# A change to a kernel

A Trainium2 kernel in raw Bass. Each change is traced through the code before it is run; then its result is given, and at the end why.

## The inputs

From the reference program:

~~~python
D_MODEL = 1024
BATCH = 1
SEQ = 256
DEPTH = 1
HEAD_DIM = 64
H_SB = 6
H_MOBA = 5
H_DSA = 5
W_SB = H_SB * HEAD_DIM
W_MOBA = H_MOBA * HEAD_DIM
W_DSA = H_DSA * HEAD_DIM
MOBA_BLOCK = 256
MOBA_TOPK = 3
MOBA_Q_CHUNK = 64
DSA_TOPK_MAX = 256
IDX_HEADS = 8
IDX_DIM = 64
Q_BLOCK = 128
D_FF = -(-8 * D_MODEL // (3 * 256)) * 256
N_BRANCH = 3
D_IN = 3 * W_SB + 3 * W_MOBA + 3 * W_DSA + IDX_HEADS * IDX_DIM + IDX_DIM + IDX_HEADS + N_BRANCH * D_MODEL
RMS_EPS = 1e-6
NEG_BIG = -1e30
ALIBI_HEADS = H_MOBA + H_DSA
kernel_name = "hybrid_sb_moba_dsa_adaln_sandwich"
_drawn_inputs = setup_inputs
def setup_inputs(seed: int = 0) -> dict:
    key = jax.random.key(seed)
    ks = jax.random.split(key, 16)
    nrm = lambda k, shape, s: jax.random.normal(k, shape, jnp.float32) * s
    L, D = DEPTH, D_MODEL
    return {
        "x": nrm(ks[0], (BATCH, SEQ, D), 1.0),
        "c": nrm(ks[1], (BATCH, D), 1.0),
        "w_ada": nrm(ks[2], (L, D, 6 * D), 0.5 * D ** -0.5),
        "b_ada": nrm(ks[3], (L, 6 * D), 0.01),
        "g_pre_mix": 1.0 + nrm(ks[4], (L, D), 0.02),
        "g_post_mix": 1.0 + nrm(ks[5], (L, D), 0.02),
        "w_in": nrm(ks[6], (L, D, D_IN), D ** -0.5),
        "b_gate": nrm(ks[7], (L, N_BRANCH * D), 0.01),
        "w_proj_sb": nrm(ks[8], (L, W_SB, D), W_SB ** -0.5),
        "w_proj_moba": nrm(ks[9], (L, W_MOBA, D), W_MOBA ** -0.5),
        "w_proj_dsa": nrm(ks[10], (L, W_DSA, D), W_DSA ** -0.5),
        "w_o": nrm(ks[11], (L, D, D), D ** -0.5),
        "g_pre_ffn": 1.0 + nrm(ks[12], (L, D), 0.02),
        "g_post_ffn": 1.0 + nrm(ks[13], (L, D), 0.02),
        "w_up": nrm(ks[14], (L, D, 2 * D_FF), D ** -0.5),
        "w_down": nrm(ks[15], (L, D_FF, D), D_FF ** -0.5),
    }
def setup_inputs(seed=0):
    import zlib
    import numpy as np
    out = dict(_drawn_inputs(seed))
    spreads = {}
    factors = {'b_ada': 2.875,
     'g_pre_mix': 2.873,
     'g_post_mix': 8.0,
     'b_gate': 21.505,
     'g_pre_ffn': 22.579,
     'g_post_ffn': 33.176}
    for name, (base, spread) in spreads.items():
        noise = np.random.default_rng([zlib.crc32(name.encode()), seed]).standard_normal(out[name].shape)
        drawn = base * np.exp(spread * noise) if base else spread * noise
        out[name] = __import__('jax').numpy.asarray(drawn.astype(out[name].dtype))
    for name, factor in factors.items():
        out[name] = (out[name] * factor).astype(out[name].dtype)
    return out
~~~

## The kernel

This version passes the check below. Parts that the changes do not touch are left out, as marked.

~~~python
from contextlib import ExitStack
import concourse.bass as bass
from concourse import mybir
F32 = mybir.dt.float32
F32R = mybir.dt.float32r
ALU = mybir.AluOpType
ACT = mybir.ActivationFunctionType
AX_X = mybir.AxisListType.X
P = 128
D = 1024
KC = D // P
S = 256
TT = S // P
HD = 64
H_SB, H_MB, H_DS, H_IX = 6, 5, 5, 8
W_SB, W_MB, W_DS, W_IX = H_SB * HD, H_MB * HD, H_DS * HD, H_IX * HD
FF = 2816
TOPK = min(256, S // 4)
EPS = 1e-6
SCALE = HD ** -0.5
MASKED = -1e30
TAKEN = -3e38
LOWEST = -3.4e38
SLOPES = [2.0 ** (-8.0 * (i + 1) / (H_MB + H_DS)) for i in range(H_MB + H_DS)]
CAUSAL = 3 * P
BANK = 512
# ... lines 27 to 29 left out
T_QIX, T_KIX, T_QMB, T_KMB, T_QSB, T_KSB, T_QDS, T_KDS = 0, 4, 5, 8, 11, 14, 17, 20
V_MB, V_SB, V_DS = 0, W_MB, W_MB + W_SB
GATE_BLOCKS = 3 * D // BANK
MIX_BLOCKS = [(O_KIX, HD + H_IX), (O_QIX, W_IX), (O_QMB, W_MB - HD), (O_KMB - HD, HD + W_MB), (O_VMB, W_MB),
              (O_QSB, W_SB), (O_KSB, W_SB), (O_VSB, W_SB), (O_QDS, W_DS - HD), (O_KDS - HD, HD + W_DS), (O_VDS, W_DS)]
MIX_BLOCKS += [(O_GATE + BANK * i, BANK) for i in range(GATE_BLOCKS)]
KEY_BLOCKS = (3, 9)
N_MIX = len(MIX_BLOCKS)
PROJ_COLS = 256
N_PROJ = D // PROJ_COLS
B_PROJ = N_MIX
B_WO = B_PROJ + N_PROJ
B_FFN = B_WO + 2
FSTEP = 2 * P
N_FFN = FF // FSTEP
def mix_units():
    units = []
    def features(b, tile, cols, base=0):
        for n, c in enumerate(range(0, cols, P)):
            units.append((b, "features", base + c, min(P, cols - c), tile + n))
    def tokens(b, what, base, cols, dest):
        for t in range(TT):
            units.append((b, what, base, cols, (t, dest)))
    def keys(b, tq, tk, cols):
        features(b, tk, cols - HD)
        units.append((b, "last head", cols - HD, P, (tk + cols // P, tq + cols // P)))
# ... lines 56 to 69 left out
UNITS = mix_units()
N_UNITS = len(UNITS)
FIRST_GATE = N_UNITS - 3 * D // P
UNITS_DONE = [max(n for n, u in enumerate(UNITS) if u[0] == b) + 1 for b in range(N_MIX)]
PROJ_DONE = [N_UNITS + 2 * (i + 1) for i in range(N_PROJ)]
WO_DONE = [PROJ_DONE[-1] + 4, PROJ_DONE[-1] + 6]
BLOCK_DONE = UNITS_DONE + PROJ_DONE + WO_DONE
def y_done(t, n):
    return PROJ_DONE[-1] + 3 * t + 2 + n
O_CHUNK = {"mb": [3, 3, 4, 4, 7], "sb": [0, 0, 1, 1, 2, 2], "ds": [5, 5, 6, 6, 8]}
N_OCH = 9
FULL_OCH = 7
BRANCH_CHUNKS = {"sb": [0, 1, 2], "mb": [3, 4, 7], "ds": [5, 6, 8]}
HEADS = [("mb", h, T_QMB, T_KMB, V_MB) for h in range(H_MB)]
HEADS += [("sb", h, T_QSB, T_KSB, V_SB) for h in range(H_SB)]
HEADS += [("ds", h, T_QDS, T_KDS, V_DS) for h in range(H_DS)]
N_HEADS = len(HEADS)
HEAD_START = 13
HEAD_EVERY = 2
SCORES_AT = {HEAD_START + HEAD_EVERY * n: n for n in range(N_HEADS)}
EXP_AT = {u + 1: n for u, n in SCORES_AT.items()}
NORM_AT = {u + 2: n for u, n in SCORES_AT.items()}
SECOND_AT = {u + 3: n for u, n in SCORES_AT.items()}
PAIRS = [(n, n + 1) for n in range(N_HEADS - 1) if HEADS[n][0] == HEADS[n + 1][0] and HEADS[n][1] % 2 == 0]
OUTPUT_AT = {}
# ... lines 95 to 99 left out
TOGETHER_AT = {u: (n, n + 1) if (n, n + 1) in PAIRS else (n,) for u, n in SCORES_AT.items() if (n - 1, n) not in PAIRS}
LOGITS_AT = {5 + h: h for h in range(H_IX)}
LOGIT_PAIR_AT = {5 + 2 * j: j for j in range(H_IX // 2)}
TOPK_ROUNDS = TOPK // 8
ROUND_AT = {25 + r: r for r in range(TOPK_ROUNDS)}
N_SOFT = H_MB + H_DS
SOFT_NO = {n: i for i, n in enumerate(n for n in range(N_HEADS) if HEADS[n][0] != "sb")}
SB_FIRST = H_MB
SB_NO = {n: i for i, n in enumerate(n for n in range(N_HEADS) if HEADS[n][0] == "sb")}
def z_place(n):
    branch, h = HEADS[n][0:2]
    if branch == "mb":
        return 2 + n % 2
    if branch == "sb":
        return 2 + h % 4
    return (5, 4, 2, 3, 2)[h]
Z_BEFORE = {n: max([m for m in range(n) if z_place(m) == z_place(n)], default=None) for n in range(N_HEADS)}
def softs_before(n):
    return sum(1 for m in SOFT_NO if m < n)
def pieces_at():
    plan = {}
    for b in range(N_MIX):
        us = [n for n, u in enumerate(UNITS) if u[0] == b]
        for q in range(4):
            plan.setdefault(us[q * len(us) // 4], []).append((b + 1, q))
    return plan
PIECES_AT = pieces_at()
ADA_COLS = 4 * BANK
ADA_UNIT = [2, 4, 6, 9, 12, 15, 18, 22, 25, 28, 31, 34, 37, 40, 43, 46]
ADA_AT = {u: n for n, u in enumerate(ADA_UNIT)}
SUM_AT = {ADA_UNIT[g * KC - 1] + 2: g for g in (1, 2)}
TURN_AT = {u + 1: g for u, g in SUM_AT.items()}
COLUMNS_AT = {u + 1: g for u, g in TURN_AT.items()}
MERGE_PIECES = [[(1, q) for q in range(4)]]
MERGE_PIECES += [[(f // 2 + 2, 0), (f // 2 + 2, 1)] if f % 2 else [(f // 2 + 1, 2), (f // 2 + 1, 3)] for f in range(1, KC - 1)]
MERGE_PIECES += [[(KC // 2 + 1, q) for q in range(4)]]
VEC_GATE, VEC_ADA, VEC_PRE_MIX, VEC_POST_MIX, VEC_PRE_FFN, VEC_POST_FFN, VEC_END = (
    0, 3 * KC, 9 * KC, 10 * KC, 11 * KC, 12 * KC, 13 * KC)
SIGMOID_FROM = max(EXP_AT) + 4
EARLY_GATES = SIGMOID_FROM - FIRST_GATE
SIGMOID_BATCHES = 3
def raw_uses():
    uses = [("ada", u) for u in range(2)]
    uses += [("block", b) for b in range(B_FFN)]
    return uses
RAW = raw_uses()
N_RAW = len(RAW)
LOADS = {b: 1 for b in range(B_FFN)}
LOADS.update({b: 7 for b in range(B_PROJ, B_WO)})
LOADS.update({b: 2 for b in KEY_BLOCKS})
def raw_arrivals():
    count, out = [0, 0], []
    for r, (kind, b) in enumerate(RAW):
        count[r % 2] += 16 * (1 if kind == "ada" else LOADS[b])
        out.append(count[r % 2])
    return out, count
RAW_ARRIVED, RAW_COUNT = raw_arrivals()
RAW_OF_BLOCK = {b: r for r, (kind, b) in enumerate(RAW) if kind == "block"}
def decoder_layer(nc, x, c, w_ada, b_ada, g_pre_mix, g_post_mix, w_in, b_gate, w_proj_sb,
                  w_proj_moba, w_proj_dsa, w_o, g_pre_ffn, g_post_ffn, w_up, w_down, out):
    ctx = ExitStack()
    with ctx:
        def sb(name, shape, dt=F32, scope=ctx):
            return scope.enter_context(nc.sbuf_tensor(name, shape, dt))
        def sem(name):
            return ctx.enter_context(nc.semaphore(name))
# ... lines 166 to 175 left out
        h32 = xn[:, :, :].rearrange("p t (k n) -> p (t k) n", n=S)
        ident = sb("ident", [P, P])
        ccol = sb("ccol", [P, KC])
        csil = sb("csil", [P, KC])
        crep = sb("crep", [P, KC, 32])
        col = [sb(f"col{g}", [P, 16]) for g in range(3)]
        ssq = sb("ssq", [P, 8, 2])
        var, root_, rinv = (sb(name, [P, 8]) for name in ("var", "root", "rinv"))
        warm = sb("warm", [P, 1])
        qscale = sb("qscale", [P, 6])
        mix = ExitStack()
        v = sb("v", [P, TT, D], scope=mix)
        qk = sb("qk", [P, 3 * KC, S], scope=mix)
        gates = qk
        ohi = sb("ohi", [P, N_OCH, S], F32R, scope=mix)
        olo = sb("olo", [P, FULL_OCH, S], F32R, scope=mix)
        acc = sb("acc", [P, ADA_COLS], scope=mix)
        mrow = sb("mrow", [P, BANK], scope=mix)
        wix = sb("wix", [P, TT, H_IX], scope=mix)
        dist = sb("dist", [P, CAUSAL], scope=mix)
        dsel = sb("dsel", [P, CAUSAL], scope=mix)
        tri = sb("tri", [P, P], scope=mix)
        neg1 = sb("neg1", [P, P], scope=mix)
        vec_rows = sb("vec_rows", [VEC_END, P], scope=mix)
        vecs = sb("vecs", [P, VEC_END], scope=mix)
        score = sb("score", [P, CAUSAL], scope=mix)
        work = sb("work", [P, CAUSAL], scope=mix)
        wixt = work[0:HD + H_IX, 0:S]
        top8 = sb("top8", [P, TT, 8], scope=mix)
        bufa = [sb(f"bufa{i}", [P, CAUSAL], scope=mix) for i in range(2)]
        bufp = [sb(f"bufp{i}", [P, CAUSAL], scope=mix) for i in range(2)]
        buft = [sb(f"buft{i}", [P, CAUSAL], scope=mix) for i in range(2)]
        smax = sb("smax", [P, 2, TT], scope=mix)
        ssum = sb("ssum", [P, 2, TT], scope=mix)
        gp = [[b[:, 0:S] for b in bufs] for bufs in ((bufa[0], bufa[1], bufp[0]), (bufp[1], buft[0], buft[1]))]
        mix.close()
        start = ExitStack()
        ada_end = [sb(f"ada_end{i}", [P, KC * BANK], scope=start) for i in range(2)]
# ... lines 214 to 224 left out
        psum = ctx.enter_context(nc.psum_tensor("psum", [P, 8, BANK], F32))
        bank = [psum[:, i, :] for i in range(8)]
        B_UNIT, B_Z, B_T, B_O, B_ADA = 0, 2, 4, 6, 7
        B_Y = ((6, 0), (4, 6))
        B_TURNED = (2, 4)
        B_UP = ((2, 3), (0, 1))
# ... lines 231 to 244 left out
        c_ready = sem("c_ready")
        act_step, dve_step = sem("act_step"), sem("dve_step")
        ss_ready, var_ready, sqrt_ready, xn_ready = sem("ss_ready"), sem("var_ready"), sem("sqrt_ready"), sem("xn_ready")
        x_turned, h_act, h_dve, h_hi, h_lo = sem("x_turned"), sem("h_act"), sem("h_dve"), sem("h_hi"), sem("h_lo")
        wix_turned, wix_ready, dve_scaled = sem("wix_turned"), sem("wix_ready"), sem("dve_scaled")
        col_ready = sem("col_ready")
        gain_out, gain_in = [None, sem("gain_out1"), sem("gain_out2")], [None, sem("gain_in1"), sem("gain_in2")]
        vec_in, vec_turned, vec_ready = sem("vec_in"), sem("vec_turned"), sem("vec_ready")
        logits, relu_ready, score_added, score_masked = (sem("logits"), sem("relu_ready"), sem("score_added"),
                                                        sem("score_masked"))
        z_ready, max_ready, exp_ready, p_ready = sem("z_ready"), sem("max_ready"), sem("exp_ready"), sem("p_ready")
        p_turned, pt_ready = sem("p_turned"), sem("pt_ready")
        ln_ready, sp_ready, sp_masked, sums, a_ready, a_masked = (sem("ln_ready"), sem("sp_ready"), sem("sp_masked"),
# ... lines 258 to 273 left out
        def turned(c):
            return bank[(2, 3, 4, 6)[c % 4]][:, S * (c // 4):S * (c // 4 + 1)]
        def block_view(buf, b):
            if b < N_MIX:
                n = MIX_BLOCKS[b][1]
                return buf[:, 0:KC * n].rearrange("p (k n) -> p k n", n=n)
            if b < B_WO:
                return buf[:, 0:N_OCH * PROJ_COLS].rearrange("p (k n) -> p k n", n=PROJ_COLS)
            if b < B_FFN:
                return buf[:, :].rearrange("p (k n) -> p k n", n=D)
            return buf[:, :].rearrange("p (k n) -> p k n", n=BANK)
        def block_parts(b):
            every = slice(None)
            if b == 1:
                return [(P, every, slice(P * q, P * (q + 1))) for q in range(4)]
            if b < N_MIX or b >= B_FFN:
                return [(P, slice(2 * q, 2 * q + 2), every) for q in range(4)]
            if b < B_WO:
                return [(P, slice(0, 3), every), (P, slice(3, 5), every), (P, slice(5, FULL_OCH), every),
                        (P, slice(FULL_OCH, N_OCH), every)]
            return [(P, slice(q, q + 1), every) for q in range(4)]
        gain_dram = nc.dram_tensor("gains", (3, D), F32).ap()
        GAIN_COLUMNS = [None, slice(0, KC), slice(KC, 2 * KC)]
        def hold(b):
            return BLOCK_DONE[b - 2] if b >= 2 else 0
# ... lines 299 to 381 left out
        def _(pool):
            pool.memset(ident[:, :], 0.0).then_inc(consts, 1)
            pool.memset(tri[:, :], -1.0).then_inc(consts, 1)
            pool.memset(neg1[:, :], -1.0).then_inc(consts, 1)
            pool.iota(bufa[0][:, 0:P].bitcast(mybir.dt.int32), pattern=[[1, P]], base=0, channel_multiplier=-1).then_inc(consts, 1)
            pool.iota(bufa[0][:, P:CAUSAL].bitcast(mybir.dt.int32), pattern=[[1, 2 * P]], base=-P, channel_multiplier=-1).then_inc(consts, 1)
            pool.wait_ge(consts, 5)
            pool.affine_select(out=ident[:, :], in_=ident[:, :], compare_op=ALU.not_equal, fill=1.0,
                               base=0, pattern=[[-1, P]], channel_multiplier=1).then_inc(consts, 1)
            pool.affine_select(out=tri[:, :], in_=tri[:, :], compare_op=ALU.is_ge, fill=0.0,
# ... lines 392 to 397 left out
            def load_part(n):
                if n == 0:
                    pool.wait_ge(h_lo, 4)
                else:
                    pool.wait_ge(acc_done, n)
                pool.dma_start(ada_part, ada_dram[:, n % KC, ADA_COLS * (1 + n // KC):ADA_COLS * (2 + n // KC)]).then_inc(part_in, 16)
            def store_gain(g):
                pool.wait_ge(col_ready, g + 1)
                pool.dma_start(gain_dram[g, :].rearrange("(k p) -> p k", p=P), col[g][:, GAIN_COLUMNS[g]],
                               allow_slow_non_contiguous=True).then_inc(gain_out[g], 16)
            def load_gain(g):
                pool.wait_ge(gain_out[g], 16)
                pool.dma_start(gb[g][:, :], gain_dram[g:g + 1, :].to_broadcast([P, D])).then_inc(gain_in[g], 16)
            load_part(0)
            for u in range(N_UNITS):
                if u == max(LOGITS_AT):
                    pool.wait_ge(score_added, TT * H_IX)
                    for c0 in (0, 2 * P):
# ... lines 416 to 429 left out
                        pool.affine_select(out=bufp[n % 2][:, c0:c0 + P], in_=bufp[n % 2][:, c0:c0 + P], compare_op=ALU.is_gt, fill=0.0,
                                           base=0, pattern=[[1, P]], channel_multiplier=-1).then_inc(sp_masked, 1)
                if u in ADA_AT:
                    n = ADA_AT[u]
                    if n + 1 < 2 * KC:
                        load_part(n + 1)
                if u == max(min(COLUMNS_AT) + 1, ADA_UNIT[KC] + 1):
                    store_gain(1)
            store_gain(2)
            pool.wait_ge(o_lo, N_HEADS)
            load_gain(1)
            def merge_lo(f):
                pool.wait_ge(m_hi, f + 1)
                pool.tensor_tensor(hlo[:, f, :], h32[:, f, :], hhi[:, f, :].bitcast(F32), ALU.subtract).then_inc(m_lo, 1)
            for f in range(KC):
# ... lines 445 to 447 left out
                pool.wait_ge(gated, 3 * (f + 1))
                pool.wait_ge(pool_step, f + 1)
                pool.tensor_tensor(h32[:, f, :], g[0], g[2], ALU.add).then_inc(merged, 1)
                if f:
                    merge_lo(f - 1)
            merge_lo(KC - 1)
            load_gain(2)
        @block.scalar
        def _(act):
            steps = [0]
            def then(ins):
                steps[0] += 1
                ins.then_inc(act_step, 1)
                act.wait_ge(act_step, steps[0])
            def cut_hi(b, q):
                if q == 0:
                    r = RAW_OF_BLOCK[b]
                    act.wait_ge(raw_in[r % 2], RAW_ARRIVED[r])
                    if b >= 2:
                        act.wait_ge(units, hold(b))
                r = RAW_OF_BLOCK[b]
                p, chunks, cols = block_parts(b)[q]
                act.activation(block_view(whi[b % 2], b)[0:p, chunks, cols], block_view(raw[r % 2], b)[0:p, chunks, cols],
                               ACT.Copy).then_inc(w_hi, 1)
            def square_sum(j, n, src, squares):
                act.activation(squares, src, ACT.Square, accum_out=ssq[:, j, n:n + 1]).then_inc(ss_ready, 1)
            def root(j):
                act.wait_ge(var_ready, j + 1)
                act.activation(root_[:, j:j + 1], var[:, j:j + 1], ACT.Sqrt).then_inc(sqrt_ready, 1)
            def load_roots():
                act.activation(warm[:, :], csil[:, 0:1], ACT.Sqrt, scale=0.0, bias=1.0)
            def modulate(t):
                j = TT + t
                act.wait_ge(x_turned, 2 * j + 1)
                act.wait_ge(col_ready, 3)
                for c in range(4):
                    ins = act.activation(hx[:, t, c, :], bank[B_TURNED[t]][:, P * c:P * (c + 1)], ACT.Identity,
                                         bias=col[1][:, 8 + c:9 + c], scale=col[2][:, c:c + 1])
                ins.then_inc(h_act, 1)
            def cut_h(t):
                j, tokens = TT + t, slice(P * t, P * (t + 1))
                for half, ready in enumerate((h_act, h_dve)):
                    act.wait_ge(ready, 4 + t + 1)
                    act.activation(hhi[:, 4 * half:4 * half + 4, tokens], hx[:, t, 4 * half:4 * half + 4, :],
                                   ACT.Copy).then_inc(h_hi, 1)
            def take_unit(u):
                b, what, c0, n, dest = UNITS[u]
                src = bank[B_UNIT + u % 2]
                act.wait_ge(units, u + 1)
                if what == "index keys and weights":
                    act.activation(qk[0:HD, dest, :], src[0:HD, 0:S], ACT.Copy)
                    act.activation(qk[HD:2 * HD, dest, :], src[0:HD, 0:S], ACT.Copy)
                    ins = act.activation(wixt[HD:n, :], src[HD:n, 0:S], ACT.Copy)
                elif what == "features":
                    scale = SCALE if T_QSB <= dest < T_KSB else 1.0
                    if T_QMB <= dest < T_KMB:
                        scale = qscale[0:n, dest - T_QMB:dest - T_QMB + 1]
                    elif T_QDS <= dest < T_KDS:
                        scale = qscale[0:n, 3 + dest - T_QDS:4 + dest - T_QDS]
                    ins = act.activation(qk[0:n, dest, :], src[0:n, 0:S], ACT.Copy, scale=scale)
                elif what == "last head":
                    for part, scale in enumerate((1.0, SCALE / SLOPES[8 + (dest[1] >= T_QDS)])):
                        ins = act.activation(qk[0:HD, dest[part], :], src[HD * part:HD * (part + 1), 0:S], ACT.Copy, scale=scale)
                elif what == "values":
                    ins = act.activation(v[:, dest[0], dest[1]:dest[1] + n], src[:, 0:n], ACT.Copy)
                else:
                    if u == FIRST_GATE:
                        act.wait_ge(vec_ready, 1)
                    ins = act.activation(gates[:, dest, :], src[:, 0:S], ACT.Sigmoid if u >= SIGMOID_FROM else ACT.Identity,
                                         bias=vecs[:, VEC_GATE + dest:VEC_GATE + dest + 1])
                ins.then_inc(unit_read, 1)
# ... lines 519 to 533 left out
            act.wait_ge(x_turned, 2 * TT)
            act.wait_ge(col_ready, 1)
            for pair in range(4):
                c = 2 * pair
                act.activation(h32[:, c, :], turned(c), ACT.Identity, bias=col[0][:, c:c + 1],
                               scale=col[0][:, 8 + c:9 + c]).then_inc(h_act, 1)
                act.wait_ge(h_act, pair + 1)
                act.wait_ge(h_dve, pair + 1)
                act.activation(hhi[:, 2 * pair:2 * pair + 2, :], h32[:, 2 * pair:2 * pair + 2, :], ACT.Copy).then_inc(h_hi, 1)
            for u in range(N_UNITS):
                for b, q in PIECES_AT.get(u, []):
# ... lines 545 to 578 left out
                if u in OUTPUT_AT:
                    heads = OUTPUT_AT[u]
                    parts, ch = HD * len(heads), O_CHUNK[HEADS[heads[0]][0]][HEADS[heads[0]][1]]
                    act.wait_ge(o_ready, heads[-1] + 1)
                    act.activation(ohi[0:parts, ch, :], bank[B_O][0:parts, 0:S], ACT.Copy).then_inc(o_hi, len(heads))
                if u in SECOND_AT:
                    n = SECOND_AT[u]
                    if n >= 2:
                        act.wait_ge(o_ready, n - 1)
                    if n in SB_NO:
                        act.wait_ge(sums, SB_NO[n] + 1)
                        act.activation(buft[n % 2][:, :], bank[z_place(n)][:, 0:CAUSAL], ACT.Exp).then_inc(a_ready, 1)
                    else:
                        act.wait_ge(p_turned, SOFT_NO[n] + 1)
                        act.activation(buft[n % 2][:, :], bank[B_T][:, 0:CAUSAL], ACT.Copy).then_inc(pt_ready, 1)
                if SIGMOID_FROM <= u < SIGMOID_FROM + SIGMOID_BATCHES:
                    i = u - SIGMOID_FROM
                    if i == 0:
                        act.wait_ge(unit_read, SIGMOID_FROM)
                    tiles = slice(EARLY_GATES * i // SIGMOID_BATCHES, EARLY_GATES * (i + 1) // SIGMOID_BATCHES)
                    act.activation(gates[:, tiles, :], gates[:, tiles, :], ACT.Sigmoid).then_inc(sig_ready, 1)
            for f in range(KC):
                for b, q in MERGE_PIECES[f]:
                    cut_hi(B_PROJ + b, q)
                act.wait_ge(merged, f + 1)
                act.wait_ge(units, N_UNITS)
                act.activation(hhi[:, f, :], h32[:, f, :], ACT.Copy).then_inc(m_hi, 1)
            load_roots()
            def cut_up_hi(i, slot, q, first=False):
                if q == 0:
                    act.wait_ge(raw_in[slot], RAW_COUNT[slot] + 16 * (i + 1 + slot))
                    if first:
                        act.wait_ge(units, BLOCK_DONE[B_WO + 1])
                    else:
                        act.wait_ge(up_done, 4 * (i - 1))
                act.activation(block_view(whi[slot], B_FFN)[:, 2 * q:2 * q + 2, :],
                               block_view(raw[slot], B_FFN)[:, 2 * q:2 * q + 2, :], ACT.Copy).then_inc(up_hi, 1)
            def cut_down_hi(i, slot, first=False):
                act.wait_ge(down_in[slot], 8 * (i + 1 + slot))
                if not first:
                    act.wait_ge(down_done, i - 1)
                act.activation(dhi[slot][:, :, :], draw[slot][:, :, :], ACT.Copy).then_inc(d_hi, 1)
            def norm_y(k, t):
                j = 2 + 2 * t if k == 0 else 6 + t
                for n in range(2):
                    if k == 0:
                        act.wait_ge(units, y_done(t, n))
                    else:
                        act.wait_ge(down_done, N_FFN - 2 + 2 * t + n + 1)
                    square_sum(j, n, bank[B_Y[k][t] + n][:, :], squares[n])
                    if k == 0 and t == 1 and n == 0:
                        modulate(0)
                root(j)
            def norm_new_x(t):
                for n in range(2):
                    act.wait_ge(x_new, 2 * t + n + 1)
                    square_sum(3 + 2 * t, n, xt[:, t, BANK * n:BANK * (n + 1)], squares[n])
                root(3 + 2 * t)
# ... lines 637 to 644 left out
            def silu_tile(i, slot, j, whole):
                if whole:
                    act.wait_ge(up_done, 2 * (j + 1))
                    src = bank[j][:, 0:S]
                else:
                    act.wait_ge(gate_summed, 2 * (i - 1) + j + 1)
                    src = fsil[slot][:, j, :]
                act.activation(fsil[slot][:, j, :], src, ACT.Silu).then_inc(silu_done, 1)
            def f_part(i, slot, j):
                act.wait_ge(f_ready, 2 * i + j + 1)
                act.activation(fhi[slot][:, j, :], fsil[slot][:, j, :], ACT.Copy).then_inc(f_hi, 1)
            def step(i, slot, first, last):
                if not last:
# ... lines 658 to 680 left out
        def _(dve):
            steps = [0]
            def then(ins):
                steps[0] += 1
                ins.then_inc(dve_step, 1)
                dve.wait_ge(dve_step, steps[0])
            def cut_lo(b, q):
                dve.wait_ge(w_hi, 4 * b + q + 1)
                r = RAW_OF_BLOCK[b]
                p, chunks, cols = block_parts(b)[q]
                if B_PROJ <= b < B_WO and q == 3:
                    p = HD
                    if b < B_PROJ + 2:
                        dve.memset(block_view(wlo[b % 2], b)[HD:P, chunks, cols].bitcast(F32), 0.0)
                dve.tensor_tensor(block_view(wlo[b % 2], b)[0:p, chunks, cols], block_view(raw[r % 2], b)[0:p, chunks, cols],
                                  block_view(whi[b % 2], b)[0:p, chunks, cols].bitcast(F32), ALU.subtract).then_inc(w_lo, 1)
            def inverse_root(j, meanwhile=lambda: None):
                v, r, t = var[:, j:j + 1], rinv[:, j:j + 1], root_[:, j:j + 1]
                dve.wait_ge(ss_ready, 2 * j + 1)
                then(dve.tensor_scalar(v, ssq[:, j, 0:1], 1.0 / D, EPS, ALU.mult, ALU.add))
                dve.wait_ge(ss_ready, 2 * j + 2)
                dve.scalar_tensor_tensor(v, ssq[:, j, 1:2], 1.0 / D, v, ALU.mult, ALU.add).then_inc(var_ready, 1)
                meanwhile()
                dve.wait_ge(sqrt_ready, j + 1)
                then(dve.reciprocal(r, t))
                then(dve.tensor_scalar(t, v, r, r, ALU.mult, ALU.mult))
                then(dve.tensor_scalar(t, t, -0.5, 1.5, ALU.mult, ALU.add))
                then(dve.tensor_scalar(r, r, t, None, ALU.mult))
            def spread_root(j, t):
                dve.tensor_scalar(diag[t], ident[:, :], rinv[:, j:j + 1], None, ALU.mult).then_inc(xn_ready, 1)
            def modulate(t):
                j = TT + t
                dve.wait_ge(x_turned, 2 * j + 2)
                for c in range(4, 8):
                    ins = dve.tensor_scalar(hx[:, t, c, :], bank[B_TURNED[t] + 1][:, P * (c - 4):P * (c - 3)], col[2][:, c:c + 1],
                                            col[1][:, 8 + c:9 + c], ALU.mult, ALU.add)
                ins.then_inc(h_dve, 1)
            def cut_h(t):
                j, tokens = TT + t, slice(P * t, P * (t + 1))
                for half in range(2):
                    dve.wait_ge(h_hi, 2 * j + half + 1)
                    dve.tensor_tensor(hlo[:, 4 * half:4 * half + 4, tokens], hx[:, t, 4 * half:4 * half + 4, :],
                                      hhi[:, 4 * half:4 * half + 4, tokens].bitcast(F32), ALU.subtract).then_inc(h_lo, 1)
# ... lines 724 to 739 left out
            def accumulate(n):
                k = n % KC
                dve.wait_ge(part_in, 16 * (n + 1))
                if n == 0:
                    ins = dve.tensor_scalar(acc[:, :], ada_part, csil[:, 0:1], None, ALU.mult)
                elif k == 0:
                    dve.wait_ge(summed, n // KC + 1)
                    ins = dve.tensor_scalar(acc[:, :], ada_part, csil[:, 0:1], None, ALU.mult)
                else:
                    dve.wait_ge(acc_done, n)
                    ins = dve.scalar_tensor_tensor(acc[:, :], ada_part, csil[:, k:k + 1], acc[:, :], ALU.mult, ALU.add)
                ins.then_inc(acc_done, 1)
            def rows(g):
                dve.wait_ge(summed, g + 1)
                dve.tensor_copy(mrow[:, :], bank[B_ADA][:, :]).then_inc(m_ready, 1)
            for i, (h, ds) in enumerate((h, ds) for ds in (0, 1) for h in (0, 2, 4)):
                for odd in range(2 if h < 4 else 1):
                    ins = dve.memset(qscale[HD * odd:HD * (odd + 1), i:i + 1], SCALE / SLOPES[2 * (h + odd) + ds])
            ins.then_inc(qscale_set, 1)
            dve.wait_ge(c_ready, 1)
            dve.tensor_copy(crep[:, :, :], csil[:, :, None].to_broadcast([P, KC, 32])).then_inc(c_ready, 1)
            for t in range(TT):
                inverse_root(t)
# ... lines 763 to 773 left out
            def odd_chunk(pair):
                c = 2 * pair + 1
                dve.tensor_scalar(h32[:, c, :], turned(c), col[0][:, 8 + c:9 + c], col[0][:, c:c + 1],
                                  ALU.mult, ALU.add).then_inc(h_dve, 1)
# ... lines 778 to 784 left out
            def reach(n):
                return dsel if HEADS[n][0] == "ds" else dist
            for u in range(N_UNITS):
# ... lines 788 to 821 left out
                if u in EXP_AT and EXP_AT[u] in SB_NO:
# ... lines 823 to 826 left out
                    if n >= 2:
                        if n - 2 in SB_NO:
                            dve.wait_ge(sums, SB_NO[n - 2] + 1)
                        else:
                            dve.wait_ge(p_turned, SOFT_NO[n - 2] + 1)
                    dve.scalar_tensor_tensor(bufp[n % 2][:, :], z, 0.0, bufa[n % 2][:, :], ALU.max, ALU.add).then_inc(sp_ready, 1)
                if u in SCORES_AT and SCORES_AT[u] in SOFT_NO:
                    n = SCORES_AT[u]
# ... lines 835 to 844 left out
                    then(ins)
                    dve.tensor_scalar(smax[:, n % 2, :], smax[:, n % 2, :], -slope, None, ALU.mult).then_inc(max_ready, 1)
                if u in ROUND_AT:
                    r = ROUND_AT[u]
# ... lines 849 to 869 left out
            def merge_tile(f):
                if f == 0:
                    dve.wait_ge(sig_ready, SIGMOID_BATCHES)
                    dve.wait_ge(unit_read, N_UNITS)
                dve.wait_ge(units, N_UNITS + f + 1)
                if f >= 2:
                    dve.wait_ge(merged, f - 1)
                for br in range(3):
                    dve.tensor_tensor(gp[f % 2][br], bank[2 * br + 1 - f % 2][:, 0:S], gates[:, KC * br + f, :], ALU.mult).then_inc(gated, 1)
# ... lines 879 to 888 left out
                def gain(n):
                    dve.wait_ge(ss_ready, 2 * j + n + 1)
                    ins = dve.tensor_tensor(xn[:, t, halves[n]], bank[B_Y[k][t] + n][:, :], gb[k + 1][:, halves[n]], ALU.mult)
                    ins.then_inc(dve_scaled, 1)
# ... lines 893 to 902 left out
            def cut_up_lo(i, slot, q):
                dve.wait_ge(up_hi, 4 * (i - 1) + q + 1)
                dve.tensor_tensor(block_view(wlo[slot], B_FFN)[:, 2 * q:2 * q + 2, :], block_view(raw[slot], B_FFN)[:, 2 * q:2 * q + 2, :],
                                  block_view(whi[slot], B_FFN)[:, 2 * q:2 * q + 2, :].bitcast(F32), ALU.subtract).then_inc(up_lo, 1)
            def cut_down_lo(i, slot):
                dve.wait_ge(d_hi, i + 1)
                dve.tensor_tensor(dlo[slot][:, :, :], draw[slot][:, :, :], dhi[slot][:, :, :].bitcast(F32), ALU.subtract).then_inc(d_lo, 1)
# ... lines 910 to 916 left out
            def halves_sum(dst, src):
                return dve.tensor_reduce(dst, src.rearrange("p (a s) -> p s a", a=2), AX_X, ALU.add)
            def gate_sum(i, slot, j):
                if j == 0:
                    dve.wait_ge(f_hi, 2 * (i - 1))
                dve.wait_ge(up_done, 4 * i + 2 * j + 1)
                halves_sum(fsil[slot][:, j, :], bank[B_UP[j][0]]).then_inc(gate_summed, 1)
            def f_tile(i, slot, j, whole=False):
                if whole:
                    dve.wait_ge(silu_done, j + 1)
                    dve.tensor_tensor(fsil[slot][:, j, :], bank[j][:, S:2 * S], fsil[slot][:, j, :], ALU.mult).then_inc(f_ready, 1)
                    return
                dve.wait_ge(up_done, 4 * i + 2 * j + 2)
                halves_sum(usum[:, j, :], bank[B_UP[j][1]]).then_inc(u_summed, 1)
                dve.wait_ge(silu_done, 2 * i + j + 1)
                dve.wait_ge(u_summed, 2 * (i - 1) + j + 1)
                dve.tensor_tensor(fsil[slot][:, j, :], usum[:, j, :], fsil[slot][:, j, :], ALU.mult).then_inc(f_ready, 1)
            def f_rest(i, slot, j):
                dve.wait_ge(f_hi, 2 * i + j + 1)
                dve.tensor_tensor(flo[slot][:, j, :], fsil[slot][:, j, :], fhi[slot][:, j, :].bitcast(F32), ALU.subtract).then_inc(f_lo, 1)
# ... lines 937 to 964 left out
        def _(pe):
            def three(dst, a, b, first, last):
                pe.matmul(dst, a[0], b[0], start=first, stop=False)
                pe.matmul(dst, a[0], b[1], start=False, stop=False)
                return pe.matmul(dst, a[1], b[0], start=False, stop=last)
            def product(k, w):
                for j in range(4):
                    mm = pe.matmul(bank[B_ADA][32 * j:32 * j + 32, :], crep[:, k, :], w[:, BANK * j:BANK * (j + 1)],
                                   start=k == 0, stop=k == KC - 1, tile_position=(0, 32 * j))
                return mm
# ... lines 975 to 986 left out
                pe.sem_inc(summed, 1)
            def sum_acc(g):
                pe.wait_ge(acc_done, g * KC)
                if g == 1:
                    pe.wait_ge(wix_ready, 1)
                else:
                    pe.wait_ge(col_ready, 2)
                for j in range(4):
                    mm = pe.matmul(bank[B_ADA][32 * j:32 * j + 32, :], neg1[:, 0:32], acc[:, BANK * j:BANK * (j + 1)],
                                   start=True, stop=True, tile_position=(0, 32 * j))
                mm.then_inc(summed, 1)
            def turn_rows(g):
                pe.wait_ge(m_ready, g + 1)
                for n in range(4):
                    mm = pe.transpose(bank[B_ADA][:, P * n:P * (n + 1)], mrow[:, P * n:P * (n + 1)], ident[:, :])
                mm.then_inc(m_turned, 1)
            def turn_x(k, t):
                pe.wait_ge(xn_ready, 2 * k + t + 1)
                for half in range(2):
                    for c in range(4 * half, 4 * half + 4):
                        if k == 0:
                            dst = turned(c)[:, P * t:P * (t + 1)]
                        else:
                            dst = bank[B_TURNED[t] + half][:, P * (c % 4):P * (c % 4 + 1)]
                        mm = pe.matmul(dst, xt[:, t, P * c:P * (c + 1)], diag[t], start=True, stop=True)
                    mm.then_inc(x_turned, 1)
            def unit(u):
# ... lines 1014 to 1035 left out
            def query_major(heads, done):
                for dst, q, k, p0 in heads:
                    pe.matmul(dst[:, 0:P], q[p0:p0 + HD, 0:P], k[p0:p0 + HD, 0:P], start=True, stop=True)
                for dst, q, k, p0 in heads:
                    pe.matmul(dst[:, P:CAUSAL], q[p0:p0 + HD, P:S], k[p0:p0 + HD, :], start=True, stop=True).then_inc(done, 1)
            def key_major(heads, done):
                for dst, q, k, p0 in heads:
                    pe.matmul(dst[:, 0:S], k[p0:p0 + HD, 0:P], q[p0:p0 + HD, :], start=True, stop=False, skip_group_check=True)
                for dst, q, k, p0 in heads:
                    pe.matmul(dst[:, S:CAUSAL], k[p0:p0 + HD, P:S], q[p0:p0 + HD, P:S], start=False, stop=True,
                              skip_group_check=True).then_inc(done, 1)
            def scores(together):
                for n in together:
# ... lines 1049 to 1062 left out
            def second(n):
                if n in SB_NO:
# ... lines 1065 to 1067 left out
                    pe.matmul(z[:, 0:CAUSAL], tri[:, :], s[:, :], start=False, stop=False, skip_group_check=True)
                    pe.matmul(z[:, P:S], neg1[:, :], s[:, S:CAUSAL], start=False, stop=True, skip_group_check=True).then_inc(sums, 1)
                else:
                    i = SOFT_NO[n]
# ... lines 1072 to 1080 left out
            def output(heads):
# ... lines 1082 to 1088 left out
                for keys in range(2):
                    for n in heads:
# ... lines 1091 to 1095 left out
                        else:
                            pe.matmul(dst[:, P:S], v[:, 1, cols], a[:, S:CAUSAL], start=False, stop=True,
                                      skip_group_check=True).then_inc(o_ready, 1)
            pe.wait_ge(consts, 10)
            pe.wait_ge(c_ready, 2)
            pe.wait_ge(vec_in, 16 * 6)
            pe.transpose(bank[0][:, 0:VEC_END], vec_rows[:, :], ident[0:VEC_END, 0:VEC_END]).then_inc(vec_turned, 1)
            for t in range(TT):
                turn_x(0, t)
            first_products()
            turn_rows(0)
            for u in range(N_UNITS):
                unit(u)
                if u == 2:
                    pe.wait_ge(unit_read, 1)
                    pe.wait_ge(col_ready, 1)
                    for t in range(TT):
                        mm = pe.transpose(bank[B_ADA][:, H_IX * t:H_IX * (t + 1)], wixt[HD:HD + H_IX, P * t:P * (t + 1)],
                                          ident[HD:HD + H_IX, HD:HD + H_IX])
                    mm.then_inc(wix_turned, 1)
                if u in SUM_AT:
                    sum_acc(SUM_AT[u])
                if u in TURN_AT:
                    turn_rows(TURN_AT[u])
                if u in LOGIT_PAIR_AT:
                    j = LOGIT_PAIR_AT[u]
                    if j == 0:
                        pe.wait_ge(unit_read, 5)
                        pe.wait_ge(vec_ready, 1)
                    if j >= 2:
                        pe.wait_ge(relu_ready, 2 * (j - 1))
# ... lines 1127 to 1134 left out
            for f in range(KC):
# ... lines 1136 to 1140 left out
                    pe.wait_ge(o_hi, N_HEADS)
                    pe.wait_ge(o_lo, N_HEADS)
                if f == 0:
                    pe.wait_ge(unit_read, N_UNITS - 1)
                elif f == 1:
                    pe.wait_ge(unit_read, N_UNITS)
                    pe.wait_ge(col_ready, 3)
                else:
                    pe.wait_ge(gated, 3 * (f - 1))
                w = [block_view(x[b % 2], b)[:, :, P * (f % 2):P * (f % 2 + 1)] for x in (whi, wlo)]
                for i, branch in enumerate(("sb", "mb", "ds")):
                    dst = bank[2 * i + 1 - f % 2][:, 0:S]
                    for c, ch in enumerate(BRANCH_CHUNKS[branch]):
                        if ch < FULL_OCH:
                            mm = three(dst, [x[:, ch, :] for x in w], [ohi[:, ch, :], olo[:, ch, :]], c == 0, c == 2)
                        else:
                            pe.matmul(dst, w[0][:, ch, :], ohi[:, ch, :], start=False, stop=False)
                            mm = pe.matmul(dst, w[1][:, ch, :], ohi[:, ch, :], start=False, stop=True)
                mm.then_inc(units, 1)
            def out_part(t, half, n, kk):
                b, k = B_WO + half, 4 * half + kk
                return three(bank[B_Y[0][t] + n][:, :], [x[:, k, P * t:P * (t + 1)] for x in (hhi, hlo)],
                             [block_view(x[b % 2], b)[:, kk, BANK * n:BANK * (n + 1)] for x in (whi, wlo)],
                             k == 0, k == KC - 1)
            for t in range(TT):
                if t == 1:
# ... lines 1167 to 1185 left out
            def first_up(t, j):
                w = block_view(raw[1], B_FFN)
                for a in range(2):
                    for k in range(KC):
                        if j == 0 and a == 0 and k == 0:
                            pe.wait_ge(h_act, 4 + t + 1)
                        if j == 0 and a == 0 and k == KC // 2:
                            pe.wait_ge(h_dve, 4 + t + 1)
                        mm = pe.matmul(bank[j][:, S * a + P * t:S * a + P * (t + 1)],
                                       w[:, k, FSTEP * a + P * j:FSTEP * a + P * (j + 1)], hx[:, t, k, :],
                                       start=k == 0, stop=k == KC - 1)
                return mm
# ... lines 1198 to 1228 left out
            def down_part(i, slot, t, n, first, last):
                for j in range(2):
                    mm = three(bank[B_Y[1][t] + n][:, :], [x[:, j, P * t:P * (t + 1)] for x in (fhi[slot], flo[slot])],
                               [x[slot][:, j, BANK * n:BANK * (n + 1)] for x in (dhi, dlo)],
                               first and j == 0, last and j == 1)
                return mm
            def down_ready(i):
                pe.wait_ge(d_hi, i + 1)
                pe.wait_ge(d_lo, i + 1)
                pe.wait_ge(f_lo, 2 * (i + 1))
            def down(i, slot, first):
                down_ready(i)
                for t in range(TT):
                    for n in range(2):
                        mm = down_part(i, slot, t, n, first, False)
                mm.then_inc(down_done, 1)
# ... lines 1245 to 1253 left out
            for t in range(TT):
# ... lines 1255 to 1258 left out
                for n in range(2):
                    down_part(N_FFN - 1, 1, t, n, False, True).then_inc(down_done, 1)
_INS = ["x", "c", "w_ada", "b_ada", "g_pre_mix", "g_post_mix", "w_in", "b_gate", "w_proj_sb", "w_proj_moba",
        "w_proj_dsa", "w_o", "g_pre_ffn", "g_post_ffn", "w_up", "w_down"]
_OUTS = [((1, S, D), "float32")]
def kernel(**inputs):
# ... lines 1265 to 1270 left out
    for name in _INS:
        a = _np.ascontiguousarray(inputs[name])
        arrays[f"in_{name}_dram"] = a
        args.append(nc.dram_tensor(f"in_{name}_dram", a.shape, _mybir.dt.from_np(a.dtype), kind="ExternalInput").ap())
    for i, (shape, dtype) in enumerate(_OUTS):
        dt = _mybir.dt.from_np(_np.dtype(dtype))
        args.append(nc.dram_tensor(f"out_{i}_dram", shape, dt, kind="ExternalOutput").ap())
# ... lines 1278 to 1281 left out
~~~

## The check

Each version is built for the chip and then run in the instruction-level simulator with its race detector on. The run must end, and the outputs must be finite and agree with the reference within bounds. A version can fail by a data race, a semaphore race, a deadlock, NaN or inf, wrong values, a read of memory that it has not written, or a refusal by the build. The simulator fills memory that was never written with NaN and refuses most reads of bytes that still belong to an earlier tile. The race detector takes semaphore waits and drains, with what follows from them, as order. Queue order serves between TensorE's matmuls and transposes, except in the row-tile case below; on another engine it does not order a compute instruction's write after an earlier compute instruction's read, whatever the distance. It also counts as data races, when nothing orders them, two engines on one PSUM bank and 32-partition quadrant, reads included; two matmuls from different row tiles of one tiling mode into one bank and quadrant; and two Pool instructions in which different Q7 cores both read or both write the same 16 partitions, the cores being counted from each operand's start partition. A wait on an engine's compute instruction covers its earlier compute instructions. Most reads of SBUF or PSUM bytes last written under another tensor's name are refused, padding included.

## Change 1, to the kernel above

~~~diff
--- before.py
+++ after.py
@@ -130,6 +130,7 @@
 SUM_AT = {ADA_UNIT[g * KC - 1] + 2: g for g in (1, 2)}
 TURN_AT = {u + 1: g for u, g in SUM_AT.items()}
 COLUMNS_AT = {u + 1: g for u, g in TURN_AT.items()}
+GAIN_AT = {u + 2: g for u, g in COLUMNS_AT.items() if g == 1}
 MERGE_PIECES = [[(1, q) for q in range(4)]]
 MERGE_PIECES += [[(f // 2 + 2, 0), (f // 2 + 2, 1)] if f % 2 else [(f // 2 + 1, 2), (f // 2 + 1, 3)] for f in range(1, KC - 1)]
 MERGE_PIECES += [[(KC // 2 + 1, q) for q in range(4)]]
@@ -191,6 +192,7 @@
         olo = sb("olo", [P, FULL_OCH, S], F32R, scope=mix)
         acc = sb("acc", [P, ADA_COLS], scope=mix)
         mrow = sb("mrow", [P, BANK], scope=mix)
+        grow = [None] + [sb(f"grow{g}", [KC, P], scope=mix) for g in (1, 2)]
         wix = sb("wix", [P, TT, H_IX], scope=mix)
         dist = sb("dist", [P, CAUSAL], scope=mix)
         dsel = sb("dsel", [P, CAUSAL], scope=mix)
@@ -248,6 +250,7 @@
         x_turned, h_act, h_dve, h_hi, h_lo = sem("x_turned"), sem("h_act"), sem("h_dve"), sem("h_hi"), sem("h_lo")
         wix_turned, wix_ready, dve_scaled = sem("wix_turned"), sem("wix_ready"), sem("dve_scaled")
         col_ready = sem("col_ready")
+        gain_turned, grow_ready = sem("gain_turned"), sem("grow_ready")
         gain_out, gain_in = [None, sem("gain_out1"), sem("gain_out2")], [None, sem("gain_in1"), sem("gain_in2")]
         vec_in, vec_turned, vec_ready = sem("vec_in"), sem("vec_turned"), sem("vec_ready")
         logits, relu_ready, score_added, score_masked = (sem("logits"), sem("relu_ready"), sem("score_added"),
@@ -402,9 +405,8 @@
                     pool.wait_ge(acc_done, n)
                 pool.dma_start(ada_part, ada_dram[:, n % KC, ADA_COLS * (1 + n // KC):ADA_COLS * (2 + n // KC)]).then_inc(part_in, 16)
             def store_gain(g):
-                pool.wait_ge(col_ready, g + 1)
-                pool.dma_start(gain_dram[g, :].rearrange("(k p) -> p k", p=P), col[g][:, GAIN_COLUMNS[g]],
-                               allow_slow_non_contiguous=True).then_inc(gain_out[g], 16)
+                pool.wait_ge(grow_ready, g)
+                pool.dma_start(gain_dram[g, :].rearrange("(k p) -> k p", p=P), grow[g][:, :]).then_inc(gain_out[g], 16)
             def load_gain(g):
                 pool.wait_ge(gain_out[g], 16)
                 pool.dma_start(gb[g][:, :], gain_dram[g:g + 1, :].to_broadcast([P, D])).then_inc(gain_in[g], 16)
@@ -433,9 +435,8 @@
                     n = ADA_AT[u]
                     if n + 1 < 2 * KC:
                         load_part(n + 1)
-                if u == max(min(COLUMNS_AT) + 1, ADA_UNIT[KC] + 1):
+                if u == ADA_UNIT[KC] + 3:
                     store_gain(1)
-            store_gain(2)
             pool.wait_ge(o_lo, N_HEADS)
             load_gain(1)
             def merge_lo(f):
@@ -451,6 +452,7 @@
                 if f:
                     merge_lo(f - 1)
             merge_lo(KC - 1)
+            store_gain(2)
             load_gain(2)
         @block.scalar
         def _(act):
@@ -490,6 +492,9 @@
                     act.wait_ge(ready, 4 + t + 1)
                     act.activation(hhi[:, 4 * half:4 * half + 4, tokens], hx[:, t, 4 * half:4 * half + 4, :],
                                    ACT.Copy).then_inc(h_hi, 1)
+            def keep_gain(g):
+                act.wait_ge(gain_turned, g)
+                act.activation(grow[g][:, :], bank[B_ADA][0:KC, 0:P], ACT.Copy).then_inc(grow_ready, 1)
             def take_unit(u):
                 b, what, c0, n, dest = UNITS[u]
                 src = bank[B_UNIT + u % 2]
@@ -591,6 +596,8 @@
                     else:
                         act.wait_ge(p_turned, SOFT_NO[n] + 1)
                         act.activation(buft[n % 2][:, :], bank[B_T][:, 0:CAUSAL], ACT.Copy).then_inc(pt_ready, 1)
+                if u in GAIN_AT:
+                    keep_gain(GAIN_AT[u])
                 if SIGMOID_FROM <= u < SIGMOID_FROM + SIGMOID_BATCHES:
                     i = u - SIGMOID_FROM
                     if i == 0:
@@ -603,6 +610,8 @@
                 act.wait_ge(merged, f + 1)
                 act.wait_ge(units, N_UNITS)
                 act.activation(hhi[:, f, :], h32[:, f, :], ACT.Copy).then_inc(m_hi, 1)
+                if f == 1:
+                    keep_gain(2)
             load_roots()
             def cut_up_hi(i, slot, q, first=False):
                 if q == 0:
@@ -990,7 +999,7 @@
                 if g == 1:
                     pe.wait_ge(wix_ready, 1)
                 else:
-                    pe.wait_ge(col_ready, 2)
+                    pe.wait_ge(grow_ready, 1)
                 for j in range(4):
                     mm = pe.matmul(bank[B_ADA][32 * j:32 * j + 32, :], neg1[:, 0:32], acc[:, BANK * j:BANK * (j + 1)],
                                    start=True, stop=True, tile_position=(0, 32 * j))
@@ -1000,6 +1009,9 @@
                 for n in range(4):
                     mm = pe.transpose(bank[B_ADA][:, P * n:P * (n + 1)], mrow[:, P * n:P * (n + 1)], ident[:, :])
                 mm.then_inc(m_turned, 1)
+            def turn_gain(g):
+                pe.wait_ge(col_ready, g + 1)
+                pe.transpose(bank[B_ADA][0:KC, 0:P], col[g][:, GAIN_COLUMNS[g]], ident[:, :]).then_inc(gain_turned, 1)
             def turn_x(k, t):
                 pe.wait_ge(xn_ready, 2 * k + t + 1)
                 for half in range(2):
@@ -1117,6 +1129,8 @@
                     sum_acc(SUM_AT[u])
                 if u in TURN_AT:
                     turn_rows(TURN_AT[u])
+                if u in GAIN_AT:
+                    turn_gain(GAIN_AT[u])
                 if u in LOGIT_PAIR_AT:
                     j = LOGIT_PAIR_AT[u]
                     if j == 0:
@@ -1144,7 +1158,6 @@
                     pe.wait_ge(unit_read, N_UNITS - 1)
                 elif f == 1:
                     pe.wait_ge(unit_read, N_UNITS)
-                    pe.wait_ge(col_ready, 3)
                 else:
                     pe.wait_ge(gated, 3 * (f - 1))
                 w = [block_view(x[b % 2], b)[:, :, P * (f % 2):P * (f % 2 + 1)] for x in (whi, wlo)]
@@ -1157,6 +1170,8 @@
                             pe.matmul(dst, w[0][:, ch, :], ohi[:, ch, :], start=False, stop=False)
                             mm = pe.matmul(dst, w[1][:, ch, :], ohi[:, ch, :], start=False, stop=True)
                 mm.then_inc(units, 1)
+                if f == 1:
+                    turn_gain(2)
             def out_part(t, half, n, kk):
                 b, k = B_WO + half, 4 * half + kk
                 return three(bank[B_Y[0][t] + n][:, :], [x[:, k, P * t:P * (t + 1)] for x in (hhi, hlo)],
~~~

### Trace

1. The hunks, in order.
 - `GAIN_AT` is added, derived from `COLUMNS_AT`.
 - `grow[1]`, `grow[2]`: [8, 128] F32, 512 bytes a partition each, `scope=mix`, between `mrow` and `wix`.
 - Semaphores `gain_turned`, `grow_ready` are added.
 - `store_gain` waits on `grow_ready` and reads `grow[g]` in rows of 512 bytes instead of `col[g]`.
 - Pool: `store_gain(1)` moves to u == 28; `store_gain(2)` moves behind `merge_lo(KC - 1)`.
 - ACT: `keep_gain(g)` copies bank 7, [0:8, 0:128], to `grow[g]`; it is called at `GAIN_AT` and after merge tile f == 1.
 - PE: `sum_acc(2)` waits on `grow_ready` 1 instead of `col_ready` 2; `turn_gain(g)` transposes into bank 7 at `GAIN_AT` and after projection f == 1; the `col_ready` 3 wait ahead of f == 1 is removed.

2. Schedule numbers. `ADA_UNIT[7]` = 22 and `ADA_UNIT[15]` = 46, so `SUM_AT` = {24: 1, 48: 2}, `TURN_AT` = {25: 1, 49: 2}, `COLUMNS_AT` = {26: 1, 50: 2}, `GAIN_AT` = {28: 1}. `ADA_UNIT[8] + 3` = 28. The blocks give 1+4+2+3+2+3+3+2+2+3+2+24 = 51 units, so u = 50 is the last trip and every key is reached.

3. Operands of the transpose. Input `col[g][:, GAIN_COLUMNS[g]]` is [128, 8], identity [128, 128], output [8, 128] F32 in one bank. Slices are 0:8 for g = 1 and 8:16 for g = 2, both inside 16 columns. ACT reads PSUM and writes SBUF, which is legal. Element (k, p) of `grow` is `col[p, k]`, and the DRAM row is `(k p)`, so values match. All 8x128 elements are written before the DMA reads them.

4. Is bank 7 free for `turn_gain(1)`? It waits `col_ready` 2, the wait formerly used by `sum_acc(2)` to reuse this bank. `columns` is left out, so where it increments is not visible. ACT waits `gain_turned` 1 and increments `grow_ready`. `sum_acc(2)` at u = 48 waits `grow_ready` 1, which implies the ACT read ended, and through it `col_ready` 2. Closed.

5. Can u = 28 deadlock? PE needs DVE's columns(1) from trip 26, which follows PE's own trip 25. ACT's `keep_gain(1)` comes after its `SECOND_AT` work for head 6, which needs PE's trip-28 work; PE reaches that after `turn_gain(1)`, which does not need ACT's keep. Pool waits `grow_ready` 1 after `load_part(10)` and the printed masks. No printed cycle.

6. Removed `col_ready` 3 wait. Projection f = 1 writes banks 0, 2, 4, while columns(2) concerns bank 7. Banks 2 and 4 are also score banks; PE's `o_hi` and `o_lo` waits of 16 stand behind the head chain. `turn_gain(2)` then waits `col_ready` 3 itself, before writing bank 7. Closed.

7. Bank 7 afterwards: `B_Y[0][0]` = 6, so `out_part` for t = 0, n = 1 writes bank 7. Is ACT's `keep_gain(2)` over? `MERGE_PIECES` gives tiles 5 and 6 the pieces of block `B_PROJ + 4` = `B_WO`, cut by ACT after `keep_gain(2)` at f = 1. The output matmuls read those weights, so any correct wait for them covers the keep. The exact wait is left out, but the data dependence forces it.

8. Deadlock at the merge: `keep_gain(2)` needs `gain_turned` 2, which PE gives after f = 1 with `col_ready` 3 from DVE's trip 50. DVE does that before `merge_tile(0)`. PE f = 2 then waits `gated` 3 from DVE only. Pool's `merge_lo(1)` needs `m_hi` 2, incremented ahead of the keep. `store_gain(2)` needs `grow_ready` 2, already on its way. Closed. `grow_ready` and `gain_turned` each have one incrementing engine.

9. Space. From the shapes, mix up to `mrow` is 8192 + 24576 + 9216 + 7168 + 8192 + 2048 = 59392 bytes. The rest was 64 + 3072 + 1024 + 512 + 416 + 3072 + 64 + 9216 + 32 = 17472, so 76864, now 77888. The persistent part is partly left out; six 16 KiB weight buffers and four 8 KiB ones would give about 131072 + 1980, total near 210940 of about 212,800. It appears to fit.

10. Lifetime of `grow`. `mix.close()` runs before later allocations, so the later tensors (start, then whatever serves the FFN) reuse mix addresses. `grow[2]` sits at offset 59904 to 60416. Previously the DMA read `col[2]`, allocated in `ctx`, with no reuse. Is `grow[2]` read before those bytes are overwritten?
 The DMA is issued on Pool after `merge_lo(7)`. Its completion `gain_out[2]` is waited on only by `load_gain(2)`, whose completion feeds `gain_in[2]` for `gb[2]`, used by the last norm (`gb[k + 1]`, k = 1). Pool's queue is over then; no other printed increment says that the DMA read ended.

11. Who overwrites offset 59904? The FFN buffers by their indexing: `draw`, `dhi`, `dlo` 3 x 16384, `fsil`, `fhi`, `flo` 3 x 4096, `usum` 2048, `gb` 8192: 71680 bytes, most of what is left above the persistent part by step 9. A packing that full covers 59904 with some FFN buffer. The allocation lines are left out, so which one is not known. If it is `gb[2]`, `load_gain(2)` waits `gain_out[2]` and the reuse is ordered.
 Otherwise writes such as `dhi` in `cut_down_hi`, `fsil` in `silu_tile` wait on `down_in`, `up_done`. Those chains lead back to `m_lo` and `gain_in[1]`, never to `gain_out[2]`. The DMA reads its source asynchronously; the Trainium skill gives its completion semaphore as the ordering a kernel author has for a DMA. That is an unordered read against a write.

12. `grow[1]` by contrast: `load_gain(1)` waits `gain_out[1]` on Pool before the merge, and every `merged` increment follows it, so later reuse is ordered. The asymmetry belongs to `grow[2]` alone.

13. Weighing. Values, banks and waits hold in the printed code. The riskiest access is the late DMA read of `grow[2]` from recyclable mix memory, with no printed wait between its completion and FFN writers. Only a favourable placement under `gb[2]`, or an unused gap, would save it. The forecast is a data race, held with moderate confidence because the allocation lines are not visible.

Verdict before the run: it fails with a data race (chance of passing: 42 in 100).

### Result

The version read memory that it had not written, or went out of bounds.

~~~text
RuntimeError: Attempt to read data for sbuf tensor grow2 (id: 35) accessed memory that's potentially conflicting with
  - fsil1 (line 164, 
~~~

## Trying a fix

Step 11 found this: the late DMA of `store_gain(2)` reads `grow2` (id 35) after its bytes have become `fsil1`. The message is cut after "(line 164,". A repair must finish that read before `m_lo` 8 releases the FFN phase.

~~~diff
--- before.py
+++ after.py
@@ -452,6 +452,8 @@
                 if f:
                     merge_lo(f - 1)
+                if f == 3:
+                    store_gain(2)
+            pool.wait_ge(gain_out[2], 16)
             merge_lo(KC - 1)
-            store_gain(2)
             load_gain(2)
         @block.scalar
~~~

The store is issued after `merge_lo(2)`, whose `m_hi` 3 follows `keep_gain(2)` on ACT, so `grow_ready` 2 adds no cycle. `merge_lo(7)` then waits `gain_out[2]` 16, and the output matmuls need its `hlo` tile. Writers of `fsil1` behind those matmuls are ordered. No bytes or counts change. The risks are a left-out earlier writer of `fsil1`, or a left-out wait at the output matmuls that does not carry the order. Chance of passing: 85 in 100.

The patched version passed the check.

The pass confirms that a completed store before `m_lo` 8 is enough, but the "must" of the try is too strict: a wait on `gain_out[2]` ordered before the first write of the reused bytes would serve as well; which write of `fsil1` met the read stays unseen, and the patched version was not run on a chip. The patch cures the fault. It gives up the late store: `merge_lo(KC - 1)` is now held for the DMA. The `gain_out[2]` wait in `load_gain(2)` has become redundant. "the nearly full persistent part" guesses at left-out allocations.

## Why change 1 failed

The deciding rule is the check's: most reads of SBUF or PSUM bytes last written under another tensor's name are refused. It reaches this DMA because nothing holds the first write of `fsil1` behind its read, and later buffers reuse what `mix.close()` frees. Before the change the source was `col[2]`, kept for the whole kernel, so the late completion wait harmed nothing.

A chip would likely be harmed (not run): a write of the reusing buffer ahead of the read would put wrong gains in `gain_dram`, and the Trainium skill's DMA page gives the completion semaphore as the author's ordering.

The trace in hindsight. Steps 10 and 11 reached the cause. Step 13 went wrong by turning it into "The forecast is a data race". It assumed the race detector would speak first and never set the overlap against the check's refusal of a read under another tensor's name, which fits a read of reused bytes exactly. `scope=mix` beside `mix.close()` called for that test.

Step 11's "never to `gain_out[2]`" rests in part on unprinted lines, but for `fsil1` the run bears it out, since the read met bytes that had already become `fsil1`. Its way back to `m_lo` is where the patched version puts the order: the wait on `gain_out[2]` now stands ahead of the last `m_lo` increment, and the run passed with `grow` still in `mix`. The sums in steps 9 and 11 (59392, 17472, 77888, 71680) recount correctly. The removed wait of step 6 and bank 7 in steps 4 and 7 stay unchanged in the patched version.

To carry over. When a change moves a DMA's source from a kernel-wide buffer to one in a scope that is closed and reused, check that its completion is waited for before any later buffer on those addresses is written, and expect the ownership check as well as the race detector.
